# A change to a kernel

A Trainium2 kernel in Tile. Each change is traced through the code before it is run; then its result is given, and at the end why.

## The inputs

From the reference program:

~~~python
D_MODEL = 1024
BATCH = 1
SEQ = 512
DEPTH = 1
MEM_LEN = 256
CHUNK = 128
A_GROUPS = 8
A_WIDTH = D_MODEL
A_GROUP_DIM = A_WIDTH // A_GROUPS
SB_HEADS = 8
SB_HEAD_DIM = D_MODEL // SB_HEADS
SB_WIDTH = SB_HEADS * SB_HEAD_DIM
Q_BLOCK = 128
MEM_HEADS = 4
MEM_HEAD_DIM = 128
MEM_WIDTH = MEM_HEADS * MEM_HEAD_DIM
N_EXPERTS = 64
TOP_K = 8
N_GROUPS = 8
TOPK_GROUPS = 4
EXPERT_HIDDEN = 256
SHARED_HIDDEN = 256
ROUTED_SCALE = 2.5
MOE_BLOCK = 256
LN_EPS = 1e-5
ALPHA = (2 * DEPTH) ** 0.25
BETA = (8 * DEPTH) ** -0.25
IN_WIDTH = 2 * A_WIDTH + 3 * SB_WIDTH + 2 * D_MODEL
kernel_name = "hybrid_gmlp_stickbreak_mem_moe_deepnorm"
_drawn_inputs = setup_inputs
def setup_inputs(seed: int = 0) -> dict:
    key = jax.random.key(seed)
    ks = jax.random.split(key, 32)
    f32 = jnp.float32
    def nrm(k, shape, scale):
        return jax.random.normal(k, shape, f32) * scale
    return {
        "x": nrm(ks[0], (BATCH, SEQ, D_MODEL), 1.0),
        "mem": nrm(ks[1], (BATCH, MEM_LEN, D_MODEL), 1.0),
        "ln_in_g": 1.0 + nrm(ks[2], (D_MODEL,), 0.02),
        "ln_in_b": nrm(ks[3], (D_MODEL,), 0.02),
        "w_in": nrm(ks[4], (DEPTH, D_MODEL, IN_WIDTH), D_MODEL ** -0.5),
        "b_in": nrm(ks[5], (DEPTH, IN_WIDTH), 0.02),
        "ln_v_g": 1.0 + nrm(ks[6], (DEPTH, A_WIDTH), 0.02),
        "ln_v_b": nrm(ks[7], (DEPTH, A_WIDTH), 0.02),
        "w_spatial": nrm(ks[8], (DEPTH, A_GROUPS, CHUNK, CHUNK), CHUNK ** -0.5),
        "b_spatial": 1.0 + nrm(ks[9], (DEPTH, A_GROUPS, CHUNK), 0.02),
        "w_out": nrm(ks[10], (DEPTH, D_MODEL, D_MODEL), BETA * D_MODEL ** -0.5),
        "ln1_g": 1.0 + nrm(ks[11], (DEPTH, D_MODEL), 0.02),
        "ln1_b": nrm(ks[12], (DEPTH, D_MODEL), 0.02),
        "w_mem_q": nrm(ks[13], (DEPTH, D_MODEL, MEM_WIDTH), D_MODEL ** -0.5),
        "w_mem_kv": nrm(ks[14], (DEPTH, D_MODEL, 2 * MEM_WIDTH), D_MODEL ** -0.5),
        "w_mem_o": nrm(ks[15], (DEPTH, MEM_WIDTH, D_MODEL), BETA * MEM_WIDTH ** -0.5),
        "ln2_g": 1.0 + nrm(ks[16], (DEPTH, D_MODEL), 0.02),
        "ln2_b": nrm(ks[17], (DEPTH, D_MODEL), 0.02),
        "w_router": nrm(ks[18], (DEPTH, D_MODEL, N_EXPERTS), D_MODEL ** -0.5),
        "router_bias": nrm(ks[19], (DEPTH, N_EXPERTS), 0.01),
        "w_exp_gate": nrm(ks[20], (DEPTH, N_EXPERTS, D_MODEL, EXPERT_HIDDEN), D_MODEL ** -0.5),
        "w_exp_up": nrm(ks[21], (DEPTH, N_EXPERTS, D_MODEL, EXPERT_HIDDEN), D_MODEL ** -0.5),
        "w_exp_down": nrm(ks[22], (DEPTH, N_EXPERTS, EXPERT_HIDDEN, D_MODEL), BETA * EXPERT_HIDDEN ** -0.5),
        "w_sh_gate": nrm(ks[23], (DEPTH, D_MODEL, SHARED_HIDDEN), D_MODEL ** -0.5),
        "w_sh_up": nrm(ks[24], (DEPTH, D_MODEL, SHARED_HIDDEN), D_MODEL ** -0.5),
        "w_sh_down": nrm(ks[25], (DEPTH, SHARED_HIDDEN, D_MODEL), BETA * SHARED_HIDDEN ** -0.5),
        "ln3_g": 1.0 + nrm(ks[26], (DEPTH, D_MODEL), 0.02),
        "ln3_b": nrm(ks[27], (DEPTH, D_MODEL), 0.02),
    }
def setup_inputs(seed=0):
    import zlib
    import numpy as np
    out = dict(_drawn_inputs(seed))
    spreads = {}
    factors = {'ln_v_g': 3.783, 'ln_v_b': 4.184, 'b_spatial': 4.178, 'ln3_g': 2.801, 'ln3_b': 3.118}
    for name, (base, spread) in spreads.items():
        noise = np.random.default_rng([zlib.crc32(name.encode()), seed]).standard_normal(out[name].shape)
        drawn = base * np.exp(spread * noise) if base else spread * noise
        out[name] = __import__('jax').numpy.asarray(drawn.astype(out[name].dtype))
    for name, factor in factors.items():
        out[name] = (out[name] * factor).astype(out[name].dtype)
    return out
~~~

## The kernel

This version passes the check below.

~~~python
from contextlib import ExitStack
from itertools import chain
import concourse.bass as bass
import concourse.tile as tile
from concourse import mybir
from concourse.masks import make_identity
from concourse._compat import with_exitstack
FT = mybir.dt.float32
FR = mybir.dt.float32r
BF = mybir.dt.bfloat16
I32 = mybir.dt.int32
AF = mybir.ActivationFunctionType
OP = mybir.AluOpType
PSUM = bass.MemoryType.PSUM
DRAM = bass.MemoryType.DRAM
T = 512
D = 1024
KC = 8
NCH = 4
H = 8
MH = 4
ML = 256
NE = 64
EH = 256
ALPHA = 2.0 ** 0.25
EPS = 1e-5
SCALE = 128.0 ** -0.5
NEG = -1e30
@with_exitstack
def decoder_layer(ctx: ExitStack, tc: tile.TileContext, I, out, dbg=None):
    nc = tc.nc
    dbg = dbg or {}
    cp = ctx.enter_context(tc.tile_pool(name="cp", bufs=1))
    wq = ctx.enter_context(tc.tile_pool(name="wq", bufs=4))
    pp = ctx.enter_context(tc.tile_pool(name="pp", bufs=1, space=PSUM))
    dp = ctx.enter_context(tc.tile_pool(name="dp", bufs=1, space=DRAM))
    sm = ctx.enter_context(tc.tile_pool(name="sm", bufs=4))
    wr = ctx.enter_context(tc.tile_pool(name="wr", bufs=2))
    xp_ctx = ctx.enter_context(ExitStack())
    xp = xp_ctx.enter_context(tc.tile_pool(name="xp", bufs=1))
    x2d = dp.tile([T, D], FT, name="x2d")
    accd = dp.tile([T, D], FT, name="accd")
    x2dv = x2d.rearrange("(c t) d -> t c d", t=128)
    accdv = accd.rearrange("(c t) d -> t c d", t=128)
    def accps(i=None):
        return pp.tile([128, 512], FT, name="acc", tag="a", bufs=4)
    def trps():
        return pp.tile([128, 512], FT, name="trp", tag="b", bufs=2)
    def zps():
        return pp.tile([128, 512], FT, name="zp", tag="c", bufs=2)
    idf = cp.tile([128, 128], FT, name="idf")
    make_identity(nc, idf)
    mhalf = cp.tile([128, 1], FT, name="mhalf")
    nc.vector.memset(mhalf, -0.5)
    def bcast(src, n):
        return bass.AP(tensor=src.tensor, offset=src.offset, ap=[[0, 128], [1, n]])
    def split(hi, lo, src):
        nc.scalar.copy(hi, src)
        nc.vector.tensor_sub(lo, src, hi.bitcast(FT))
    def mm3(ps, s, m, start, stop):
        nc.tensor.matmul(ps, s[0], m[0], start=start, stop=False)
        nc.tensor.matmul(ps, s[0], m[1], start=False, stop=False)
        nc.tensor.matmul(ps, s[1], m[0], start=False, stop=stop)
    def wpieces(view, K, N):
        per = min(K, 4096 // N)
        kk = max(1, 1024 // N)
        for k0 in range(0, K, per):
            r = wr.tile([128, per, N], FT, name="wraw", tag="w")
            for k1 in range(0, per, per // 2):
                nc.sync.dma_start(r[:, k1:k1 + per // 2], view[:, k0 + k1:k0 + k1 + per // 2])
            for k1 in range(0, per, kk):
                hi = wq.tile([128, kk, N], FR, name="whi", tag="h")
                lo = wq.tile([128, kk, N], FR, name="wlo", tag="l")
                split(hi, lo, r[:, k1:k1 + kk])
                for j in range(kk):
                    yield k0 + k1 + j, (hi[:, j], lo[:, j])
    def resident(view, K, N):
        return [w for _, w in wpieces(view, K, N)]
    def ln_load(g, b):
        gt = xp.tile([128, D], FT, name="lng", tag="lng")
        bt = xp.tile([128, D], FT, name="lnb", tag="lnb")
        nc.sync.dma_start(gt, bcast(g, D))
        nc.sync.dma_start(bt, bcast(b, D))
        return gt, bt
    def layer_norm(dst, src, gb):
        st = sm.tile([128, 2, 6], FT, name="st", tag="st")
        for j in range(2):
            nc.vector.bn_stats(st[:, j], src[:, j * 512:(j + 1) * 512])
        mv = sm.tile([128, 2], FT, name="mv", tag="mv")
        nc.vector.bn_aggr(mv, st)
        rs = sm.tile([128, 1], FT, name="rs", tag="rs")
        nc.vector.tensor_scalar(rs, mv[:, 1:2], EPS, None, op0=OP.add)
        nc.gpsimd.tensor_tensor(rs, rs, mhalf, op=OP.pow)
        nc.vector.scalar_tensor_tensor(dst, src, mv[:, 0:1], gb[0], op0=OP.subtract, op1=OP.mult)
        nc.vector.scalar_tensor_tensor(dst, dst, rs, gb[1], op0=OP.mult, op1=OP.add)
    xTh = xp.tile([128, KC, T], FR, name="xTh")
    xTl = xp.tile([128, KC, T], FR, name="xTl")
    X = xp.tile([128, NCH, D], FT, name="X")
    def residual(c, n0, ps, sums):
        sl = X[:, c, n0:n0 + 512]
        nc.vector.scalar_tensor_tensor(sl, sl, ALPHA, ps, op0=OP.mult, op1=OP.add,
                                       accum_out=sums[:, c, n0 // 512:n0 // 512 + 1])
    def norm_in(c, gb, junk):
        nm = sm.tile([128, 1], FT, name="nm", tag="nm")
        nc.scalar.activation(junk, X[:, c], AF.Identity, accum_out=nm)
        nc.vector.tensor_scalar(nm, nm, -1.0 / D, None, op0=OP.mult)
        norm_tail(c, nm, gb, junk)
    def residual_norm(c, sums, gb, junk):
        nm = sm.tile([128, 1], FT, name="nm", tag="nm")
        nc.vector.tensor_scalar(nm, sums[:, c, 0:1], sums[:, c, 1:2], -1.0 / D, op0=OP.add, op1=OP.mult)
        norm_tail(c, nm, gb, junk)
    def norm_tail(c, nm, gb, junk):
        sq = sm.tile([128, 1], FT, name="sq", tag="sq")
        nc.scalar.activation(junk, X[:, c], AF.Square, bias=nm, accum_out=sq)
        nc.vector.tensor_scalar(sq, sq, 1.0 / D, EPS, op0=OP.mult, op1=OP.add)
        nc.gpsimd.tensor_tensor(sq, sq, mhalf, op=OP.pow)
        nc.vector.scalar_tensor_tensor(X[:, c], X[:, c], nm, gb[0], op0=OP.add, op1=OP.mult)
        nc.vector.scalar_tensor_tensor(X[:, c], X[:, c], sq, gb[1], op0=OP.mult, op1=OP.add)
    def xs(k, c):
        return xTh[:, k, c * 128:(c + 1) * 128], xTl[:, k, c * 128:(c + 1) * 128]
    def xm(k):
        return xTh[:, k], xTl[:, k]
    def transpose_split(hi, lo, src, c):
        sv = src.rearrange("t (p k) -> t k p", k=KC)
        for k0 in range(0, KC, 4):
            ps = trps().rearrange("p (k t) -> p k t", k=4)
            for k in range(4):
                nc.tensor.transpose(ps[:, k], sv[:, k0 + k], idf)
            sl = (slice(None), slice(k0, k0 + 4), slice(c * 128, (c + 1) * 128))
            split(hi[sl], lo[sl], ps)
    mp_ctx = ctx.enter_context(ExitStack())
    mp = mp_ctx.enter_context(tc.tile_pool(name="mp", bufs=1, side="right"))
    Kf = mp.tile([128, MH, ML], FT, name="Kf")
    Vf = mp.tile([128, 2, 512], FT, name="Vf")
    xv = I["x"][0].rearrange("(c t) d -> t c d", t=128)
    with tc.tile_pool(name="pk", bufs=1) as pk:
        mth = pk.tile([128, KC, ML], FR, name="mth")
        mtl = pk.tile([128, KC, ML], FR, name="mtl")
        mts = []
        w_kv = I["w_mem_kv"][0].rearrange("(p k) n -> p k n", k=KC)
        for c in range(2):
            mt = pk.tile([128, D], FT, name="mt", tag="mt", bufs=2)
            nc.sync.dma_start(mt, I["mem"][0, c * 128:(c + 1) * 128])
            mts.append(mt)
        for c in range(2):
            transpose_split(mth, mtl, mts[c], c)
        wk = wpieces(w_kv[:, :, 0:512], KC, 512)
        w0 = next(wk)
        nc.sync.dma_start(X[:, 0], xv[:, 0])
        gb = ln_load(I["ln_in_g"], I["ln_in_b"])
        junk = pk.tile([128, D], FT, name="junk")
        brow = pk.tile([56, 128], FT, name="brow")
        acc = [accps() for _ in range(MH)]
        for k, w in chain([w0], wk):
            if k == 4:
                for c in range(1, NCH):
                    nc.sync.dma_start(X[:, c], xv[:, c])
                nc.sync.dma_start(brow, I["b_in"][0].rearrange("(j p) -> j p", p=128))
            for j in range(MH):
                js = slice(j * 128, (j + 1) * 128)
                mm3(acc[j][:, 0:ML], (w[0][:, js], w[1][:, js]), (mth[:, k], mtl[:, k]), k == 0, k == KC - 1)
        for j in range(MH):
            nc.scalar.copy(Kf[:, j], acc[j][:, 0:ML])
        bps = zps()
        nc.tensor.transpose(bps[:, 0:56], brow, idf[0:56, 0:56])
        bcol = cp.tile([128, 56], FT, name="bcol")
        nc.vector.tensor_copy(bcol, bps[:, 0:56])
        for c in range(NCH):
            if c % 2 == 0:
                norm_in(c, gb, junk)
            else:
                layer_norm(X[:, c], X[:, c], gb)
            transpose_split(xTh, xTl, X[:, c], c)
        acc = [accps() for _ in range(2)]
        for k, w in wpieces(w_kv[:, :, 512:1024], KC, 512):
            for c in range(2):
                cs = slice(c * 128, (c + 1) * 128)
                mm3(acc[c], (mth[:, k, cs], mtl[:, k, cs]), w, k == 0, k == KC - 1)
        for c in range(2):
            nc.scalar.copy(Vf[:, c], acc[c])
    w_in = I["w_in"][0].rearrange("(p k) n -> p k n", k=KC)
    def proj_tok(view, N, evac):
        acc = [accps() for _ in range(NCH)]
        for k, w in wpieces(view, KC, N):
            for c in range(NCH):
                mm3(acc[c][:, 0:N], xs(k, c), w, k == 0, k == KC - 1)
        for c in range(NCH):
            evac(c, acc[c][:, 0:N])
    def proj_feat(view, N, evac):
        nb = N // 128
        acc = [accps() for _ in range(nb)]
        for k, w in wpieces(view, KC, N):
            for j in range(nb):
                s = (w[0][:, j * 128:(j + 1) * 128], w[1][:, j * 128:(j + 1) * 128])
                mm3(acc[j], s, xm(k), k == 0, k == KC - 1)
        for j in range(nb):
            evac(j, acc[j])
    nmask = cp.tile([128, 128], FT, name="nmask")
    nc.vector.memset(nmask, 0.0)
    nc.gpsimd.affine_select(nmask, nmask, pattern=[[-1, 128]], base=0, channel_multiplier=1,
                            compare_op=OP.is_gt, fill=NEG)
    ones = cp.tile([128, 1], FT, name="ones")
    nc.vector.memset(ones, 1.0)
    yp_ctx = ctx.enter_context(ExitStack())
    yq = yp_ctx.enter_context(tc.tile_pool(name="yq", bufs=1))
    Y = yq.tile([128, H, T], FT, name="Y")
    with tc.tile_pool(name="pb", bufs=1) as pb:
        ATh = pb.tile([128, NCH, T], FR, name="ATh")
        ATl = pb.tile([128, NCH, T], FR, name="ATl")
        nc.vector.memset(ATh[:, 3, 256:384].bitcast(FT), 0.0)
        nc.vector.memset(ATl[:, 3, 256:384].bitcast(FT), 0.0)
        def fm_split(tag, base, dst):
            def evac(j, ps):
                hi = pb.tile([128, T], FR, name=tag + "h", tag=tag + "h", bufs=2)
                lo = pb.tile([128, T], FR, name=tag + "l", tag=tag + "l", bufs=2)
                b = bcol[:, base + j:base + j + 1]
                nc.scalar.activation(hi, ps, AF.Identity, bias=b)
                nc.vector.scalar_tensor_tensor(lo, ps, b, hi.bitcast(FT), op0=OP.add, op1=OP.subtract)
                dst.append((hi, lo))
            return evac
        def attend(h, q, k, v):
            for i in range(NCH):
                n = 128 * (i + 1)
                nn = max(n, 256)
                tq = slice(i * 128, n)
                zp = zps()
                mm3(zp[:, 0:nn], (q[0][:, tq], q[1][:, tq]), (k[0][:, 0:nn], k[1][:, 0:nn]), True, True)
                nc.vector.tensor_tensor(zp[:, tq], zp[:, tq], nmask, op=OP.add)
                be = pb.tile([128, T], FT, name="be", tag="be", bufs=2)
                sy = pb.tile([128, T + 1], FT, name="sy", tag="sy", bufs=1)
                qq = pb.tile([128, T], FT, name="qq", tag="qq", bufs=1)
                nc.scalar.activation(be[:, 0:n], zp[:, 0:n], AF.Sigmoid, scale=SCALE)
                nc.scalar.activation(sy[:, 0:n], zp[:, 0:n], AF.Sigmoid, scale=-SCALE)
                nc.vector.memset(sy[:, n:n + 1], 1.0)
                nc.vector.tensor_tensor_scan(qq[:, 0:n][:, ::-1], sy[:, 1:n + 1][:, ::-1], ones.to_broadcast([128, n]),
                                             1.0, op0=OP.mult, op1=OP.mult)
                nc.vector.tensor_tensor(be[:, 0:n], be[:, 0:n], qq[:, 0:n], op=OP.mult)
                ps = trps().rearrange("p (j t) -> p j t", j=4)
                for j in range(i + 1):
                    nc.tensor.transpose(ps[:, j], be[:, j * 128:(j + 1) * 128], idf)
                split(ATh[:, 0:i + 1, tq], ATl[:, 0:i + 1, tq], ps[:, 0:i + 1])
            yp = zps()
            for j in range(NCH):
                t0 = min(128 * j, 256)
                mm3(yp[:, t0:T], (v[0][:, j], v[1][:, j]), (ATh[:, j, t0:T], ATl[:, j, t0:T]),
                    j == 0, j == NCH - 1)
            nc.vector.tensor_tensor(Y[:, h], Y[:, h], yp, op=OP.mult)
        for hp in range(H // 2):
            c0 = hp * 256
            qs, ks = [], []
            proj_feat(w_in[:, :, 2 * D + c0:2 * D + c0 + 256], 256, fm_split("q", 16 + 2 * hp, qs))
            proj_feat(w_in[:, :, 3 * D + c0:3 * D + c0 + 256], 256, fm_split("k", 24 + 2 * hp, ks))
            vh = pb.tile([128, NCH, 256], FR, name="vh", tag="vh")
            vl = pb.tile([128, NCH, 256], FR, name="vl", tag="vl")
            bvb = pb.tile([128, 256], FT, name="bvb", tag="bvb", bufs=2)
            nc.scalar.dma_start(bvb, bcast(I["b_in"][0, 4 * D + c0:4 * D + c0 + 256], 256))
            def v_evac(c, ps):
                nc.vector.tensor_tensor(ps, ps, bvb, op=OP.add)
                split(vh[:, c], vl[:, c], ps)
            proj_tok(w_in[:, :, 4 * D + c0:4 * D + c0 + 256], 256, v_evac)
            def gate_evac(j, ps):
                h = 2 * hp + j
                nc.scalar.activation(Y[:, h], ps, AF.Sigmoid, bias=bcol[:, 48 + h:49 + h])
            proj_feat(w_in[:, :, 6 * D + c0:6 * D + c0 + 256], 256, gate_evac)
            for j in range(2):
                dl = slice(j * 128, (j + 1) * 128)
                attend(2 * hp + j, qs[j], ks[j], (vh[:, :, dl], vl[:, :, dl]))
    up_ctx = ctx.enter_context(ExitStack())
    up = up_ctx.enter_context(tc.tile_pool(name="up", bufs=1))
    U = up.tile([128, H, T], FT, name="U")
    with tc.tile_pool(name="pa", bufs=1) as pa:
        V = pa.tile([128, NCH, D], FT, name="V")
        bva = pa.tile([128, D], FT, name="bva")
        nc.scalar.dma_start(bva, bcast(I["b_in"][0, D:2 * D], D))
        bsp = pa.tile([128, H, 128], FT, name="bsp")
        nc.scalar.dma_start(bsp.rearrange("p g t -> p (g t)"), bcast(I["b_spatial"][0], D))
        wsp = pa.tile([128, H, 128], FT, name="wsp")
        nc.scalar.dma_start(wsp, I["w_spatial"][0].rearrange("g t s -> t g s"))
        gbv = ln_load(I["ln_v_g"], I["ln_v_b"])
        def v_block(n0):
            def evac(c, ps):
                sl = V[:, c, n0:n0 + 512]
                nc.vector.tensor_tensor(sl, ps, bva[:, n0:n0 + 512], op=OP.add)
                nc.scalar.activation(sl, sl, AF.Gelu)
            proj_tok(w_in[:, :, D + n0:D + n0 + 512], 512, evac)
        def u_block(n0):
            def evac(j, ps):
                h = n0 // 128 + j
                nc.scalar.activation(U[:, h], ps, AF.Gelu, bias=bcol[:, h:h + 1])
            proj_feat(w_in[:, :, n0:n0 + 512], 512, evac)
        v_block(0)
        v_block(512)
        wT = pa.tile([128, H, 128], FT, name="wT")
        for g in range(H):
            nc.gpsimd.affine_select(wsp[:, g], wsp[:, g], pattern=[[-1, 128]], base=0,
                                    channel_multiplier=1, compare_op=OP.is_ge, fill=0.0)
        for g0 in range(0, H, 4):
            ps = trps().rearrange("p (k t) -> p k t", k=4)
            for g in range(4):
                nc.tensor.transpose(ps[:, g], wsp[:, g0 + g], idf)
            nc.vector.tensor_copy(wT[:, g0:g0 + 4], ps)
        for c in range(NCH):
            layer_norm(V[:, c], V[:, c], gbv)
        u_block(0)
        u_block(512)
        for g in range(H):
            ps = zps().rearrange("p (c t) -> p c t", c=NCH)
            for c in range(NCH):
                nc.tensor.matmul(ps[:, c], V[:, c, g * 128:(g + 1) * 128], wT[:, g],
                                 start=True, stop=True)
            tm = pa.tile([128, NCH, 128], FT, name="tm", tag="tm", bufs=2)
            nc.vector.tensor_tensor(tm, ps, bsp[:, g][:, None, :].to_broadcast([128, NCH, 128]), op=OP.add)
            uv = U[:, g].rearrange("p (c t) -> p c t", c=NCH)
            nc.vector.tensor_tensor(uv, uv, tm, op=OP.mult)
    with tc.tile_pool(name="pm", bufs=1) as pm:
        gb1 = ln_load(I["ln1_g"], I["ln1_b"])
        Mh = pm.tile([128, H, T], FR, name="Mh")
        Ml = pm.tile([128, H, T], FR, name="Ml")
        def ga_block(n0):
            def evac(j, ps):
                h = n0 // 128 + j
                sg = pm.tile([128, T], FT, name="sg", tag="sg", bufs=2)
                nc.scalar.activation(sg, ps, AF.Sigmoid, bias=bcol[:, 40 + h:41 + h])
                nc.vector.tensor_tensor(sg, sg, U[:, h], op=OP.mult)
                nc.vector.tensor_tensor(sg, sg, Y[:, h], op=OP.add)
                split(Mh[:, h], Ml[:, h], sg)
                if "mT" in dbg:
                    nc.sync.dma_start(dbg["mT"][h * 128:(h + 1) * 128], sg)
            proj_feat(w_in[:, :, 5 * D + n0:5 * D + n0 + 512], 512, evac)
        ga_block(0)
        ga_block(512)
        w_out = I["w_out"][0].rearrange("(k p) n -> p k n", p=128)
        sums = pm.tile([128, NCH, 2], FT, name="sums")
        junk = pm.tile([128, D], FT, name="junk")
        acc = [accps() for _ in range(NCH)]
        for k, w in wpieces(w_out[:, :, 0:512], KC, 512):
            for c in range(NCH):
                cs = slice(c * 128, (c + 1) * 128)
                mm3(acc[c], (Mh[:, k, cs], Ml[:, k, cs]), w, k == 0, k == KC - 1)
        for c in range(NCH):
            residual(c, 0, acc[c], sums)
        wo = resident(w_out[:, :, 512:1024], KC, 512)
        for c in range(NCH):
            cs = slice(c * 128, (c + 1) * 128)
            ps = accps()
            for k in range(KC):
                mm3(ps, (Mh[:, k, cs], Ml[:, k, cs]), wo[k], k == 0, k == KC - 1)
            residual(c, 512, ps, sums)
            residual_norm(c, sums, gb1, junk)
            transpose_split(xTh, xTl, X[:, c], c)
    up_ctx.close()
    yp_ctx.close()
    if "x1" in dbg:
        nc.sync.dma_start(dbg["x1"].rearrange("(c t) d -> t c d", t=128), X)
    rp_ctx = ctx.enter_context(ExitStack())
    rt = rp_ctx.enter_context(tc.tile_pool(name="rt", bufs=1))
    iota1 = cp.tile([128, 128], FT, name="iota1")
    nc.gpsimd.iota(iota1, pattern=[[1, 128]], base=1, channel_multiplier=0,
                   allow_small_or_imprecise_dtypes=True)
    posm = cp.tile([128, NCH, NE], FT, name="posm")
    PL = 5
    pay = cp.tile([128, NCH, NE, PL], BF, name="pay")
    cnt = cp.tile([128, NE], FT, name="cnt")
    wro = rt.tile([128, KC, NE], FT, name="wro")
    nc.scalar.dma_start(wro, I["w_router"][0].rearrange("(p k) n -> p k n", k=KC))
    rb = rt.tile([128, NE], FT, name="rb")
    nc.scalar.dma_start(rb, bcast(I["router_bias"], NE))
    before = rt.tile([128, 128], BF, name="before")
    nc.vector.memset(before, 1.0)
    nc.gpsimd.affine_select(before, before, pattern=[[1, 128]], base=0, channel_multiplier=-1,
                            compare_op=OP.is_gt, fill=0.0)
    onesb = rt.tile([128, 128], BF, name="onesb")
    nc.vector.memset(onesb, 1.0)
    nc.gpsimd.iota(pay[:, :, :, 0], pattern=[[0, NCH], [0, NE]], base=0, channel_multiplier=1,
                   allow_small_or_imprecise_dtypes=True)
    nc.gpsimd.iota(pay[:, :, :, 1], pattern=[[128, NCH], [0, NE]], base=-1024, channel_multiplier=0,
                   allow_small_or_imprecise_dtypes=True)
    Mb = rt.tile([128, NCH, NE], BF, name="Mb")
    W = rt.tile([128, NCH, NE], FT, name="W")
    G12 = rt.tile([128, NCH, 12], FT, name="G12")
    nc.vector.memset(G12, NEG)
    g8 = rt.tile([128, NCH, 8], FT, name="g8")
    def route(c):
        cs = slice(c * 128, (c + 1) * 128)
        lg = zps()[:, 0:NE]
        for k in range(KC):
            nc.tensor.matmul(lg, xTh[:, k, cs].bitcast(FT), wro[:, k], start=k == 0, stop=False)
            nc.tensor.matmul(lg, xTl[:, k, cs].bitcast(FT), wro[:, k], start=False, stop=k == KC - 1)
        sc = rt.tile([128, NE], FT, name="sc", tag="sc", bufs=2)
        nc.scalar.activation(sc, lg, AF.Sigmoid)
        se = rt.tile([128, NE], FT, name="se", tag="se", bufs=2)
        nc.vector.tensor_tensor(se, sc, rb, op=OP.add)
        m8 = rt.tile([128, 8, 8], FT, name="m8", tag="m8", bufs=2)
        for g in range(8):
            nc.vector.max(m8[:, g], se[:, g * 8:(g + 1) * 8])
        nc.vector.tensor_tensor(G12[:, c, 0:8], m8[:, :, 0], m8[:, :, 1], op=OP.add)
        nc.vector.max(g8[:, c], G12[:, c, 0:8])
        nc.vector.memset(g8[:, c, 4:8], NEG)
        gr = rt.tile([128, 12], FT, name="gr", tag="gr", bufs=2)
        nc.vector.match_replace(gr, g8[:, c], G12[:, c], -NEG)
        gk = rt.tile([128, 8], FT, name="gk", tag="gk", bufs=2)
        nc.vector.tensor_scalar(gk, gr[:, 0:8], -NEG, NEG, op0=OP.is_lt, op1=OP.mult)
        sev = se.rearrange("p (g e) -> p g e", g=8)
        nc.vector.tensor_tensor(sev, sev, gk[:, :, None].to_broadcast([128, 8, 8]), op=OP.add)
        t8 = rt.tile([128, 8], FT, name="t8", tag="t8", bufs=2)
        nc.vector.max(t8, se)
        nc.vector.match_replace(se, t8, se, -NEG)
        nc.vector.tensor_scalar(Mb[:, c], se, -NEG, None, op0=OP.is_ge)
        su = rt.tile([128, 1], FT, name="su2", tag="su2", bufs=2)
        nc.vector.scalar_tensor_tensor(W[:, c], se, -NEG, sc, op0=OP.is_ge, op1=OP.mult, accum_out=su)
        nc.vector.reciprocal(su, su)
        nc.vector.tensor_scalar(W[:, c], W[:, c], su, 2.5, op0=OP.mult, op1=OP.mult)
    with tc.tile_pool(name="pc", bufs=1) as pc:
        gb2 = ln_load(I["ln2_g"], I["ln2_b"])
        KTh = pc.tile([128, MH, ML], FR, name="KTh")
        KTl = pc.tile([128, MH, ML], FR, name="KTl")
        Vh = pc.tile([128, 2, 512], FR, name="Vh")
        Vl = pc.tile([128, 2, 512], FR, name="Vl")
        sums = pc.tile([128, NCH, 2], FT, name="sums")
        junk = pc.tile([128, D], FT, name="junk")
        QTh = pc.tile([128, MH, T], FR, name="QTh")
        QTl = pc.tile([128, MH, T], FR, name="QTl")
        wqm = resident(I["w_mem_q"][0].rearrange("(p k) n -> p k n", k=KC), KC, 512)
        for hf in range(2):
            hs = slice(hf * 256, (hf + 1) * 256)
            for j in range(MH):
                js = slice(j * 128, (j + 1) * 128)
                ps = accps()[:, 0:256]
                for k in range(KC):
                    mm3(ps, (wqm[k][0][:, js], wqm[k][1][:, js]), (xTh[:, k, hs], xTl[:, k, hs]),
                        k == 0, k == KC - 1)
                nc.scalar.activation(QTh[:, j, hs], ps, AF.Copy, scale=-SCALE)
                nc.vector.scalar_tensor_tensor(QTl[:, j, hs], ps, -SCALE, QTh[:, j, hs].bitcast(FT),
                                               op0=OP.mult, op1=OP.subtract)
            if hf == 0:
                split(KTh, KTl, Kf)
                split(Vh, Vl, Vf)
        for hf in range(2):
            hs = slice(hf * 256, (hf + 1) * 256)
            for h in range(MH):
                PTh = pc.tile([128, 2, 256], FR, name="PTh", tag="PTh", bufs=2)
                PTl = pc.tile([128, 2, 256], FR, name="PTl", tag="PTl", bufs=2)
                for c in range(2):
                    cs = slice(hf * 256 + c * 128, hf * 256 + (c + 1) * 128)
                    zp = zps()
                    mm3(zp[:, 0:ML], (QTh[:, h, cs], QTl[:, h, cs]), (KTh[:, h], KTl[:, h]), True, True)
                    mx = sm.tile([128, 1], FT, name="mx", tag="mx")
                    nc.vector.tensor_reduce(out=mx, in_=zp[:, 0:ML], op=OP.min, axis=mybir.AxisListType.X)
                    ex = pc.tile([128, ML], FT, name="ex", tag="ex", bufs=3)
                    su = sm.tile([128, 1], FT, name="su", tag="su")
                    nc.scalar.activation(ex, zp[:, 0:ML], AF.Exp, scale=-1.0, bias=mx, accum_out=su)
                    nc.vector.reciprocal(su, su)
                    nc.vector.tensor_scalar(ex, ex, su, None, op0=OP.mult)
                    ps = trps().rearrange("p (j t) -> p j t", j=4)
                    for j in range(2):
                        nc.tensor.transpose(ps[:, j], ex[:, j * 128:(j + 1) * 128], idf)
                    sl = slice(c * 128, (c + 1) * 128)
                    split(PTh[:, :, sl], PTl[:, :, sl], ps[:, 0:2])
                op = accps()[:, 0:256]
                ds_ = slice(h * 128, (h + 1) * 128)
                for j in range(2):
                    mm3(op, (Vh[:, j, ds_], Vl[:, j, ds_]), (PTh[:, j], PTl[:, j]), j == 0, j == 1)
                split(QTh[:, h, hs], QTl[:, h, hs], op)
        wo = resident(I["w_mem_o"][0].rearrange("(k p) n -> p k n", p=128), MH, D)
        for c in range(NCH):
            cs = slice(c * 128, (c + 1) * 128)
            for n0 in (0, 512):
                ps = accps()
                for k in range(MH):
                    w = (wo[k][0][:, n0:n0 + 512], wo[k][1][:, n0:n0 + 512])
                    mm3(ps, (QTh[:, k, cs], QTl[:, k, cs]), w, k == 0, k == MH - 1)
                residual(c, n0, ps, sums)
            residual_norm(c, sums, gb2, junk)
            nc.scalar.dma_start(x2dv[:, c], X[:, c])
            transpose_split(xTh, xTl, X[:, c], c)
            route(c)
    if "x2" in dbg:
        nc.sync.dma_start(dbg["x2"].rearrange("(c t) d -> t c d", t=128), X)
    if "W" in dbg:
        nc.sync.dma_start(dbg["W"].rearrange("(c t) e -> t c e", t=128), W)
    nc.vector.tensor_copy(pay[:, :, :, 2], W)
    nc.vector.tensor_tensor(W, W, pay[:, :, :, 2], op=OP.subtract)
    nc.vector.tensor_copy(pay[:, :, :, 3], W)
    nc.vector.tensor_tensor(pay[:, :, :, 4], W, pay[:, :, :, 3], op=OP.subtract)
    pps = zps()
    for c in range(NCH):
        o = pps[:, c * NE:(c + 1) * NE]
        nc.tensor.matmul(o, before, Mb[:, c], start=True, stop=c == 0)
        for cc in range(c):
            nc.tensor.matmul(o, onesb, Mb[:, cc], start=False, stop=cc == c - 1)
    nc.vector.scalar_tensor_tensor(posm, pps[:, 0:NCH * NE].rearrange("p (c e) -> p c e", c=NCH), 1.0, Mb,
                                   op0=OP.add, op1=OP.mult)
    cps = zps()
    for c in range(NCH):
        nc.tensor.matmul(cps[:, 0:NE], onesb, Mb[:, c], start=c == 0, stop=c == NCH - 1)
    nc.vector.tensor_copy(cnt, cps[:, 0:NE])
    def shared():
        with tc.tile_pool(name="sh", bufs=1) as sh:
            ssum = sh.tile([128, NCH, 2], FT, name="ssum")
            HTh = sh.tile([128, 2, T], FR, name="HTh")
            HTl = sh.tile([128, 2, T], FR, name="HTl")
            wsg = resident(I["w_sh_gate"][0].rearrange("(p k) n -> p k n", k=KC), KC, EH)
            wsu = resident(I["w_sh_up"][0].rearrange("(p k) n -> p k n", k=KC), KC, EH)
            for hf in range(2):
                hs = slice(hf * 256, (hf + 1) * 256)
                for j in range(2):
                    js = slice(j * 128, (j + 1) * 128)
                    pg, pu = accps()[:, 0:256], accps()[:, 0:256]
                    for w, ps in ((wsg, pg), (wsu, pu)):
                        for k in range(KC):
                            mm3(ps, (w[k][0][:, js], w[k][1][:, js]), (xTh[:, k, hs], xTl[:, k, hs]),
                                k == 0, k == KC - 1)
                    SG = sh.tile([128, 256], FT, name="SG", tag="SG", bufs=2)
                    nc.scalar.activation(SG, pg, AF.Silu)
                    nc.vector.tensor_tensor(SG, SG, pu, op=OP.mult)
                    split(HTh[:, j, hs], HTl[:, j, hs], SG)
            wsd = resident(I["w_sh_down"][0].rearrange("(k p) n -> p k n", p=128), 2, D)
            for c in range(NCH):
                cs = slice(c * 128, (c + 1) * 128)
                for n0 in (0, 512):
                    ps = accps()
                    for k in range(2):
                        w = (wsd[k][0][:, n0:n0 + 512], wsd[k][1][:, n0:n0 + 512])
                        mm3(ps, (HTh[:, k, cs], HTl[:, k, cs]), w, k == 0, k == 1)
                    residual(c, n0, ps, ssum)
                nc.scalar.dma_start(accdv[:, c], X[:, c])
        if "acc" in dbg:
            nc.sync.dma_start(dbg["acc"].rearrange("(c t) d -> t c d", t=128), X)
    mp_ctx.close()
    w2a = ctx.enter_context(tc.tile_pool(name="w2a", bufs=1, side="right"))
    ea = ctx.enter_context(tc.tile_pool(name="ea", bufs=2, side="right"))
    late = []
    xgs = []
    for i in range(4):
        t = ea.tile([128, D], FT, name="xg%d" % i, tag="xg%d" % i, bufs=1)
        nc.gpsimd.memset(t, 0.0)
        xgs.append(t)
    gus = [Slots(w2a, 1, "w"), Slots(wr, 2, "w")]
    dns = [Slots(w2a, 2, "d")]
    nblk = [0]
    def wslot(slots, i, shape):
        i %= sum(x.n for x in slots)
        for x in slots:
            if i < x.n:
                return x.tile(shape)
            i -= x.n
    def gather(idx):
        xg = xgs.pop(0)
        nc.gpsimd.indirect_dma_start(out=xg, out_offset=None, in_=x2d,
                                     in_offset=bass.IndirectOffsetOnAxis(ap=idx, axis=0),
                                     bounds_check=T - 1, oob_is_err=False)
        return xg
    def load(gate_v, up_v, down_v):
        i = nblk[0]
        nblk[0] += 1
        wgu = wslot(gus, i, [128, 2, KC, EH])
        wd = wslot(dns, i, [128, 2, D])
        for t, v in ((wgu[:, 0], gate_v), (wgu[:, 1], up_v), (wd, down_v)):
            nc.sync.dma_start(t, v)
        return wgu, wd
    def block_up(ws, xg):
        wgu, wd = ws
        xgh = late[0].tile([128, KC, 128], FR, name="xgh", tag="xgh")
        xgl = late[0].tile([128, KC, 128], FR, name="xgl", tag="xgl")
        transpose_split(xgh, xgl, xg, 0)
        xgs.append(xg)
        hp = accps()
        for k0 in range(0, KC, 2):
            hi = wq.tile([128, 2, 2, EH], FR, name="ehi", tag="h")
            lo = wq.tile([128, 2, 2, EH], FR, name="elo", tag="l")
            split(hi, lo, wgu[:, :, k0:k0 + 2].rearrange("p g k n -> p k g n"))
            for j in range(2):
                k = k0 + j
                m = (hi[:, j].rearrange("p g n -> p (g n)"), lo[:, j].rearrange("p g n -> p (g n)"))
                mm3(hp, (xgh[:, k], xgl[:, k]), m, k == 0, k == KC - 1)
        return hp, wd
    def block_down(hp, wd, idx, gate):
        hh = late[0].tile([128, EH], FT, name="hh", tag="hh")
        nc.scalar.activation(hh, hp[:, 0:EH], AF.Silu)
        nc.vector.scalar_tensor_tensor(hh, hp[:, EH:2 * EH], gate, hh, op0=OP.mult, op1=OP.mult)
        hv = hh.rearrange("t (p k) -> t k p", k=2)
        hps = trps().rearrange("p (k t) -> p k t", k=4)
        for k in range(2):
            nc.tensor.transpose(hps[:, k], hv[:, k], idf)
        hth = late[0].tile([128, 2, 128], FR, name="hth", tag="hth")
        htl = late[0].tile([128, 2, 128], FR, name="htl", tag="htl")
        split(hth, htl, hps[:, 0:2])
        yps = [accps(), accps()]
        for k in range(2):
            hi = wq.tile([128, D], FR, name="dhi", tag="h")
            lo = wq.tile([128, D], FR, name="dlo", tag="l")
            split(hi, lo, wd[:, k])
            for j in range(2):
                js = slice(j * 512, (j + 1) * 512)
                mm3(yps[j], (hth[:, k], htl[:, k]), (hi[:, js], lo[:, js]), k == 0, k == 1)
        ys = late[0].tile([128, D], FT, name="ys", tag="ys")
        nc.scalar.copy(ys[:, 0:512], yps[0])
        nc.scalar.copy(ys[:, 512:1024], yps[1])
        nc.gpsimd.indirect_dma_start(out=accd, out_offset=bass.IndirectOffsetOnAxis(ap=idx, axis=0),
                                     in_=ys, in_offset=None, bounds_check=T - 1, oob_is_err=False,
                                     compute_op=OP.add)
    EB = 8
    idxs = ea.tile([128, NE + 1], I32, name="idxs", bufs=1)
    gates = ea.tile([128, NE + 1], FT, name="gates", bufs=1)
    def finish_lists(lps, e0, n):
        sl = slice(e0, e0 + n)
        ixf = ea.tile([128, EB], FT, name="ixf", tag="ixf")
        nc.vector.tensor_copy(ixf[:, 0:n], lps[:, :, 0])
        nc.vector.scalar_tensor_tensor(idxs[:, sl], lps[:, :, 1], 1024.0, ixf[:, 0:n], op0=OP.add, op1=OP.add)
        nc.vector.tensor_copy(ixf[:, 0:n], lps[:, :, 2])
        nc.vector.tensor_tensor(ixf[:, 0:n], ixf[:, 0:n], lps[:, :, 3], op=OP.add)
        nc.vector.tensor_tensor(gates[:, sl], ixf[:, 0:n], lps[:, :, 4], op=OP.add)
    def entry(e):
        return idxs[:, e:e + 1], gates[:, e:e + 1]
    def lists(e0, n):
        lps = zps()[:, 0:n * PL].rearrange("p (e j) -> p e j", e=n)
        for e in range(n):
            oh = ea.tile([128, NCH, 128], BF, name="oh", tag="oh", bufs=3)
            for c in range(NCH):
                nc.vector.tensor_scalar(oh[:, c], iota1, posm[:, c, e0 + e:e0 + e + 1], None, op0=OP.is_equal)
            for c in range(NCH):
                nc.tensor.matmul(lps[:, e], oh[:, c], pay[:, c, e0 + e], start=c == 0, stop=c == NCH - 1)
        finish_lists(lps, e0, n)
    wg_v = I["w_exp_gate"][0].rearrange("e (p k) n -> p e k n", k=KC)
    wu_v = I["w_exp_up"][0].rearrange("e (p k) n -> p e k n", k=KC)
    wd_v = I["w_exp_down"][0].rearrange("e (p k) n -> p e k n", k=2)
    oend = cp.tile([128, NE], FT, name="oend")
    obeg = cp.tile([128, NE], FT, name="obeg")
    eio = cp.tile([128, NE], FT, name="eio")
    jj = cp.tile([128, 1], FT, name="jj")
    novi = cp.tile([1, 1], I32, name="novi")
    def overflow_tables():
        nc.gpsimd.iota(eio, pattern=[[1, NE]], base=0, channel_multiplier=0, allow_small_or_imprecise_dtypes=True)
        nc.vector.tensor_scalar(obeg, cnt, 128.0, None, op0=OP.is_gt)
        for lim in (256.0, 384.0):
            nc.vector.scalar_tensor_tensor(obeg, cnt, lim, obeg, op0=OP.is_gt, op1=OP.add)
        nc.vector.tensor_tensor_scan(oend, obeg, ones.to_broadcast([128, NE]), 0.0, op0=OP.add, op1=OP.mult)
        nc.vector.tensor_tensor(obeg, oend, obeg, op=OP.subtract)
        nc.vector.memset(jj, 0.0)
        nc.vector.tensor_scalar(novi, oend[0:1, NE - 1:NE], 1.0, None, op0=OP.max)
    def overflow_block(op_):
        sel = op_.tile([128, NE], FT, name="sel")
        nc.vector.tensor_scalar(sel, oend, jj, None, op0=OP.is_gt)
        nc.vector.scalar_tensor_tensor(sel, obeg, jj, sel, op0=OP.is_le, op1=OP.mult)
        t1 = op_.tile([128, NE], FT, name="t1")
        base = op_.tile([128, 1], FT, name="base")
        nc.vector.scalar_tensor_tensor(t1, obeg, -1.0, sel, op0=OP.add, op1=OP.mult, accum_out=base)
        nc.vector.scalar_tensor_tensor(base, jj, base, jj, op0=OP.subtract, op1=OP.bypass)
        iob = op_.tile([128, 128], FT, name="iob")
        nc.vector.tensor_scalar(base, base, 128.0, None, op0=OP.mult)
        nc.vector.tensor_scalar(iob, iota1, base, None, op0=OP.add)
        eid = op_.tile([128, 1], FT, name="eid")
        nc.vector.scalar_tensor_tensor(t1, eio, 1.0, sel, op0=OP.mult, op1=OP.mult, accum_out=eid)
        eii = op_.tile([1, 1], I32, name="eii")
        nc.vector.tensor_copy(eii, eid[0:1])
        ps4 = op_.tile([128, NCH], FT, name="ps4")
        ps20 = op_.tile([128, NCH, PL], FT, name="ps20")
        pb20 = op_.tile([128, NCH, PL], BF, name="pb20")
        for c in range(NCH):
            nc.vector.scalar_tensor_tensor(t1, posm[:, c], 1.0, sel, op0=OP.mult, op1=OP.mult,
                                           accum_out=ps4[:, c:c + 1])
            for j in range(PL):
                nc.vector.scalar_tensor_tensor(t1, pay[:, c, :, j], 1.0, sel, op0=OP.mult, op1=OP.mult,
                                               accum_out=ps20[:, c, j:j + 1])
        nc.vector.tensor_copy(pb20, ps20)
        oh = op_.tile([128, NCH, 128], BF, name="oh2")
        lps = zps()[:, 0:PL].rearrange("p (e j) -> p e j", e=1)
        for c in range(NCH):
            nc.vector.tensor_scalar(oh[:, c], iob, ps4[:, c:c + 1], None, op0=OP.is_equal)
            nc.tensor.matmul(lps[:, 0], oh[:, c], pb20[:, c], start=c == 0, stop=c == NCH - 1)
        finish_lists(lps, NE, 1)
        nc.vector.tensor_scalar(jj, jj, 1.0, None, op0=OP.add)
        er = nc.sync.value_load(eii[0:1, 0:1], min_val=0, max_val=NE - 1)
        ws = load(wg_v[:, bass.ds(er, 1)], wu_v[:, bass.ds(er, 1)], wd_v[:, bass.ds(er, 1)])
        return (ws, gather(entry(NE)[0]), *entry(NE))
    AHEAD = 4
    gx = {}
    lists(0, AHEAD)
    for e in range(AHEAD):
        gx[e] = gather(entry(e)[0])
    lists(AHEAD, EB - AHEAD)
    overflow_tables()
    shared()
    rp_ctx.close()
    xp_ctx.close()
    w2b_ctx = ctx.enter_context(ExitStack())
    w2b = w2b_ctx.enter_context(tc.tile_pool(name="w2b", bufs=1))
    dns.append(Slots(w2b, 2, "d"))
    ep = w2b_ctx.enter_context(tc.tile_pool(name="ep", bufs=2))
    late.append(ep)
    opl = w2b_ctx.enter_context(tc.tile_pool(name="opl", bufs=1))
    queue = list(range(NE))
    queue.insert(NE - 8, None)
    later = None
    for n, e in enumerate(queue):
        if e is None:
            ws, xg, idx, gt = overflow_block(opl)
        else:
            if e % EB == EB // 2 and e + EB // 2 < NE:
                lists(e + EB // 2, EB)
            ws, xg, (idx, gt) = load(wg_v[:, e], wu_v[:, e], wd_v[:, e]), gx.pop(e), entry(e)
        up = block_up(ws, xg)
        if n + AHEAD < len(queue):
            f = queue[n + AHEAD]
            if f is not None:
                gx[f] = gather(entry(f)[0])
        if later:
            block_down(*later)
        later = (*up, idx, gt)
    block_down(*later)
    nov = nc.values_load(novi[0:1, 0:1], min_val=1, max_val=32)
    with tc.For_i(1, nov, 1):
        ws, xg, idx, gt = overflow_block(opl)
        block_down(*block_up(ws, xg), idx, gt)
    w2b_ctx.close()
    with tc.tile_pool(name="fin", bufs=1) as fin:
        g3 = fin.tile([128, D], FT, name="g3")
        b3 = fin.tile([128, D], FT, name="b3")
        nc.scalar.dma_start(g3, bcast(I["ln3_g"], D))
        nc.scalar.dma_start(b3, bcast(I["ln3_b"], D))
        ov_ = out[0].rearrange("(c t) d -> t c d", t=128)
        for c in range(NCH):
            y = fin.tile([128, D], FT, name="yf", tag="yf", bufs=4)
            nc.sync.dma_start(y, accdv[:, c])
            layer_norm(y, y, (g3, b3))
            nc.scalar.dma_start(ov_[:, c], y)
class Slots:
    def __init__(self, pool, n, tag):
        self.pool, self.n, self.tag = pool, n, tag
    def tile(self, shape):
        return self.pool.tile(shape, FT, name="wraw", tag=self.tag, bufs=self.n)
_INS = ["x", "mem", "ln_in_g", "ln_in_b", "w_in", "b_in", "ln_v_g", "ln_v_b", "w_spatial", "b_spatial",
        "w_out", "ln1_g", "ln1_b", "w_mem_q", "w_mem_kv", "w_mem_o", "ln2_g", "ln2_b",
        "w_router", "router_bias", "w_exp_gate", "w_exp_up", "w_exp_down",
        "w_sh_gate", "w_sh_up", "w_sh_down", "ln3_g", "ln3_b"]
def kernel(**inputs):
    import numpy as np
    import concourse.bacc as bacc
    from concourse.bass_utils import run_bass_kernel_spmd
    nc = bacc.Bacc("TRN2", target_bir_lowering=False, num_devices=1)
    arrays, aps = {}, {}
    for name in _INS:
        a = np.ascontiguousarray(inputs[name])
        arrays["in_%s_dram" % name] = a
        aps[name] = nc.dram_tensor("in_%s_dram" % name, a.shape, mybir.dt.from_np(a.dtype),
                                   kind="ExternalInput").ap()
    out = nc.dram_tensor("out_0_dram", (1, T, D), FT, kind="ExternalOutput").ap()
    with tile.TileContext(nc) as tc:
        decoder_layer(tc, aps, out)
    r = run_bass_kernel_spmd(nc, [arrays], core_ids=[0])
    return r.results[0]["out_0_dram"]
~~~

## The check

Each version is built for the chip and then run in the instruction-level simulator with its race detector on. The run must end, and the outputs must be finite and agree with the reference within bounds. A version can fail by a data race, a semaphore race, a deadlock, NaN or inf, wrong values, a read of memory that it has not written, or a refusal by the build. The simulator fills memory that was never written with NaN and refuses most reads of bytes that still belong to an earlier tile. Tile gives a tile its slot at its first write; tiles of one tag take their slots in the order in which the code first writes them, while other ready work may be reordered; a deadlock over slots is found when the kernel is built. The race detector takes semaphore waits and drains, with what follows from them, as order. Queue order serves between TensorE's matmuls and transposes, except in the row-tile case below; on another engine it does not order a compute instruction's write after an earlier compute instruction's read, whatever the distance. It also counts as data races, when nothing orders them, two engines on one PSUM bank and 32-partition quadrant, reads included; two matmuls from different row tiles of one tiling mode into one bank and quadrant; and two Pool instructions in which different Q7 cores both read or both write the same 16 partitions, the cores being counted from each operand's start partition. A wait on an engine's compute instruction covers its earlier compute instructions. Most reads of SBUF or PSUM bytes last written under another tensor's name are refused, padding included.

## Change 1, to the kernel above

~~~diff
--- before.py
+++ after.py
@@ -531,7 +531,7 @@
     ea = ctx.enter_context(tc.tile_pool(name="ea", bufs=2, side="right"))
     late = []
     xgs = []
-    for i in range(4):
+    for i in range(6):
         t = ea.tile([128, D], FT, name="xg%d" % i, tag="xg%d" % i, bufs=1)
         nc.gpsimd.memset(t, 0.0)
         xgs.append(t)
@@ -673,7 +673,7 @@
         er = nc.sync.value_load(eii[0:1, 0:1], min_val=0, max_val=NE - 1)
         ws = load(wg_v[:, bass.ds(er, 1)], wu_v[:, bass.ds(er, 1)], wd_v[:, bass.ds(er, 1)])
         return (ws, gather(entry(NE)[0]), *entry(NE))
-    AHEAD = 4
+    AHEAD = 6
     gx = {}
     lists(0, AHEAD)
     for e in range(AHEAD):
@@ -685,7 +685,7 @@
     xp_ctx.close()
     w2b_ctx = ctx.enter_context(ExitStack())
     w2b = w2b_ctx.enter_context(tc.tile_pool(name="w2b", bufs=1))
-    dns.append(Slots(w2b, 2, "d"))
+    dns.append(Slots(w2b, 1, "d"))
     ep = w2b_ctx.enter_context(tc.tile_pool(name="ep", bufs=2))
     late.append(ep)
     opl = w2b_ctx.enter_context(tc.tile_pool(name="opl", bufs=1))
~~~

### Trace

1. Hunks in order.
- Hunk 1: `xg%d` tiles go from 4 to 6 in pool `ea` (right side), each [128,1024] fp32, 4096 B per partition, so +8192 B.
- Hunk 2: `AHEAD` 4→6 touches `lists(0, AHEAD)`, `lists(AHEAD, EB - AHEAD)`, the prefetch `queue[n + AHEAD]`, `idxs`, the `xgs` list and PSUM tag "c".
- Hunk 3: tag "d" in `w2b` goes from 2 slots to 1, −8192 B; `dns` cycles over 3 positions.

2. Prologue. `lists(0, 6)` uses `zps()[:, 0:30]` and `ixf[:, 0:6]` of an [128,8] tile and writes `idxs[:, 0:6]`. `lists(6, 2)` writes columns 6:8. Gathers e=0..5 pop all six memset tiles and read columns already written. Shapes fit.

3. Does `xgs` run empty? Trip n: `block_up` appends one tile, and the prefetch pops one. `queue` holds None at position 56. At n=50 f is None, so one tile stays spare. At n=56 `overflow_block` pops it before `block_up`. The last prefetch is n=58 (position 64, expert 63). The count balances.

4. Are index columns written before the prefetch reads them? Writer: `if e % EB == EB // 2 and e + EB // 2 < NE: lists(e + EB // 2, EB)`, so columns 8..15 are written at e=4, 16..23 at e=12, up to 56..63 at e=52. Reader: `gx[f] = gather(entry(f)[0])` with f = n+6.
- n=0: f=6, written by `lists(6, 2)`.
- n=1: f=7, written likewise.
- n=2: f=8, reads `idxs[:, 8:9]`; `lists(8, 8)` is traced only at n=4.
- n=3: f=9, the same gap.
- n=4: `lists(8, 8)` precedes the prefetch of f=10, fine.
- n=10, 11: f=16, 17, written at e=12. The gap repeats through n=42, 43 (f=48, 49).
- n=51: position 57 is expert 56, written at e=52, also early.
With AHEAD=4 the first read of column 8 falls at n=4, just after its write; that pairing is what the `EB // 2` condition provides.

5. Does any other line write `idxs[:, 8]` first? `idxs = ea.tile([128, NE + 1], I32, name="idxs", bufs=1)` has no memset. Its only writer is `scalar_tensor_tensor(idxs[:, sl], ...)` in `finish_lists`, with `sl` 0:6 and 6:8 before n=2. The gather at n=2 precedes the write in traced order, so the dependency makes the write at n=4 wait for the read, not the reverse. The indirect DMA therefore reads index bytes never written under `idxs`, on every schedule. Those bytes are NaN fill or leftovers of `mp`'s `Kf`/`Vf`, the pool closed by `mp_ctx.close()` on the same side. If the read were let through, the NaN pattern as an index would be skipped by `bounds_check=T - 1, oob_is_err=False`. Experts 8 and 9 would then compute on stale rows, while `block_down` scatters with the correct `idx`, giving wrong values.

6. Space during `shared()`, where the +8192 B is not offset because `w2b` opens later. Bytes per partition:
- `wq`: 2 tags × 4 × 4096 = 32768. `wr`: 2 × 16384 = 32768.
- `xp`: lng, lnb 8192; xTh, xTl, X 49152; total 57344.
- `cp`: idf, nmask, iota1 1536; bcol 224; posm 1024; pay 2560; cnt, oend, obeg, eio 1024; four small tiles 128; total 6496.
- `sm`: about 1024.
- `rt`: wro 2048, rb 256, before and onesb 512, Mb 512, W 1024, G12 192, g8 128, tags about 1860; total about 6530.
- `sh`: HTh, HTl 8192; SG 2048; ssum 32; total 10272.
- `w2a`: 16384 + 16384 = 32768.
- `ea`: xg 24576, idxs and gates 576, ixf 64, oh 3072; total 28288.
The sum is about 208260 B. The Trainium skill (SBUF — State Buffer) gives about 208 KiB usable, 212992 B, leaving roughly 4700 B. It fits narrowly.

7. Space in the expert loop: +8192 in `ea` and −8192 in `w2b`, net zero.

8. Slot deadlock on "d"? `wslot(dns, i, ...)` takes i mod 3: 0 and 1 go to `w2a` (2 slots), 2 goes to `w2b` (1 slot). The tile loaded at trip i is last read in `block_down` at trip i+1. Load 3 reuses tile 0's slot, freed at trip 1. Load 5 reuses tile 2's slot, freed at trip 3. Load 64 follows tile 61, freed at trip 62. Load 65, in `For_i`, takes the `w2b` slot after tile 62, long released. Each release is traced before the load that needs it, so no cycle forms.

9. Ranking. The read of `idxs[:, 8:9]` at n=2 is certain and comes before any wrong output. A space refusal is possible only if padding exceeds about 4.7 KB. The forecast is a failure on a read of index bytes that are unwritten or held by an earlier tile, with wrong values as the fallback.

Verdict before the run: it reads memory that it has not written, or goes out of bounds (chance of passing: 3 in 100).

### Result

The version read memory that it had not written, or went out of bounds.

~~~text
RuntimeError: Attempt to read data for sbuf tensor idxs_4817 (id: 543) accessed memory that's potentially conflicting with
  - PTh_4325 (line 441, id: 484)
~~~

## Trying a fix

Steps 4 and 5 found this: `idxs_4817` is the index tile that the gather for expert 8 reads at n=2, before `lists(8, 8)` at n=4. The bytes still belong to `PTh_4325` of pool `pc`, not to `Kf` or `Vf`. The refill must follow `AHEAD`.

~~~diff
--- before.py
+++ after.py
@@ -697,6 +697,6 @@
             ws, xg, idx, gt = overflow_block(opl)
         else:
-            if e % EB == EB // 2 and e + EB // 2 < NE:
-                lists(e + EB // 2, EB)
+            if e % EB == EB - AHEAD and e + AHEAD < NE:
+                lists(e + AHEAD, EB)
             ws, xg, (idx, gt) = load(wg_v[:, e], wu_v[:, e], wd_v[:, e]), gx.pop(e), entry(e)
         up = block_up(ws, xg)
~~~

The refills move to e=2, 10, up to 50 and write columns 8..15 through 56..63, each before the prefetch of its first column. At e=58 the bound stops them. No tile is added, and the build of the failing version already accepted its space. The six `xg` tiles still balance around position 56. What remains is a hidden fault in the 3-slot cycle of tag "d" or in `For_i`, which the trace makes unlikely. Chance of passing: 91 in 100.

The patched version passed the check.

The run confirms that moving the refill to `EB - AHEAD` removes the refused read and exposes no second fault; the patched version was not run on a chip. This cures the fault: columns 8..15 are written at e=2, before the prefetch of column 8 in that trip. The six `xg` tiles, `AHEAD = 6` and the single `w2b` slot all stay. The refill is only traced two trips earlier, and the formula holds while `AHEAD` does not exceed `EB`.

## Why change 1 failed

The rule that decides is the simulator's, seen in the message: most reads of bytes still belonging to an earlier tile are refused, the gather's read of its index tile among them. In the original kernel `AHEAD = 4` protected these lines: it matched `EB // 2`, so each refill was traced before the first prefetch that needed it. By the code a chip would be harmed too (not run): stale indices skip or misfetch rows, while the scatter uses the correct `idx`.

The trace in hindsight. Steps 4 and 5 decided it. The early reads number 13: experts 8, 9, 16, 17, up to 48, 49, and 56. One clause of step 5 was a guess and is false: "NaN fill or leftovers of `mp`'s `Kf`/`Vf`"; the message names a tile of pool `pc`. The clause on "the NaN pattern as an index" rests on the same guess. The run reached the simulator, so the build found space (step 6) and no slot deadlock on tag "d" (step 8), and the patched version, with the same tiles and slots, passed. The wrong-values fallback of step 5 was not run; it is the same fault, not a second one.

To carry over. When a prefetch distance such as `AHEAD` grows, check for each prefetched index that the write of its table column (here `lists` into `idxs`) is traced before the read, especially at each batch boundary.
